# A change to a kernel

A Trainium2 kernel in raw Bass. Each change is traced through the code before it is run; then its result is given, and at the end why.

## The inputs

From the reference program:

~~~python
D_MODEL = 1024
BATCH = 1
SEQ = 256
DEPTH = 2
SSM_WIDTH = D_MODEL // 2
SSM_GROUP = 16
SSM_GROUPS = SSM_WIDTH // SSM_GROUP
SSM_STATE = 64
ATTN_WIDTH = D_MODEL - SSM_WIDTH
ATTN_HEAD_DIM = 64
ATTN_HEADS = ATTN_WIDTH // (2 * ATTN_HEAD_DIM)
IN_COLS = SSM_WIDTH + 3 * ATTN_WIDTH
D_FF = 2752
N_EXPERTS = 8
TOP_K = 2
D_FF_EXPERT = 3584
N_DENSE = (DEPTH + 1) // 2
N_MOE = DEPTH // 2
Q_BLOCK = 128
NORM_EPS = 1e-6
STEP_MIN = 1e-3
STEP_MAX = 1e-1
kernel_name = "hymba_style_s5_diffattn_moe_encoder"
~~~

The reference program's inputs, by name, type and shape:

~~~text
x: float32 [1, 256, 1024]
g_mix: float32 [2, 1024]
w_in: float32 [2, 1024, 2048]
ssm_lambda_re: float32 [2, 2, 32, 64]
ssm_lambda_im: float32 [2, 2, 32, 64]
ssm_log_step: float32 [2, 2, 32]
ssm_b_re: float32 [2, 2, 32, 64, 16]
ssm_b_im: float32 [2, 2, 32, 64, 16]
ssm_c_re: float32 [2, 2, 32, 16, 64]
ssm_c_im: float32 [2, 2, 32, 16, 64]
ssm_d: float32 [2, 512]
w_glu: float32 [2, 512, 512]
b_glu: float32 [2, 512]
g_ssm_out: float32 [2, 512]
lambda_q1: float32 [2, 64]
lambda_k1: float32 [2, 64]
lambda_q2: float32 [2, 64]
lambda_k2: float32 [2, 64]
g_subln: float32 [2, 128]
w_out: float32 [2, 1024, 1024]
g_ffn: float32 [2, 1024]
dense_w_gate: float32 [1, 1024, 2752]
dense_w_up: float32 [1, 1024, 2752]
dense_w_down: float32 [1, 2752, 1024]
w_router: float32 [1, 1024, 8]
b_router: float32 [1, 8]
moe_w_gate: float32 [1, 8, 1024, 3584]
moe_w_up: float32 [1, 8, 1024, 3584]
moe_w_down: float32 [1, 8, 3584, 1024]
g_final: float32 [1024]
~~~

## The kernel

This version passes the check below. Parts that the changes do not touch are left out, as marked.

~~~python
import math
from contextlib import ExitStack
import numpy as np
import concourse.bass as bass
from concourse import mybir
ALU = mybir.AluOpType
ACT = mybir.ActivationFunctionType
F32 = mybir.dt.float32
F32R = mybir.dt.float32r
I32 = mybir.dt.int32
U32 = mybir.dt.uint32
AX = mybir.AxisListType
P = 128
D = 1024
KT = D // P
SEQ = 256
TT = SEQ // P
DEPTH = 2
SW = 512
FT = SW // P
GROUP, STATE = 16, 64
NG = SW // GROUP
GP = NG // 2
# ... lines 24 to 26 left out
HEADS, HD = 4, 64
DFF, DFF_E, NE = 2752, 3584, 8
# ... lines 29 to 32 left out
RING = 6
AHEAD = 4
SKIP = 3
LENT = (2, 5)
PLACE = (0, 1, 4, 2, 3, 5)
CAP = P
EPS = 1e-6
ROUND = 1.5 * 2.0 ** 23
INV2PI = 1.0 / (2.0 * math.pi)
TWOPI = 6.283185
# ... lines 43 to 58 stand in the diff
        if at == i:
            work.append((f"zqkv{k}", "A"))
            if k == 0:
                work += [(f"loc{d}", "D") for d in range(2)]
# ... lines 63 to 79 stand in the diff
UL = len(UNITS)
FIRST = {}
for _i, (_s, _) in enumerate(UNITS):
    FIRST.setdefault(_s, _i)
# ... lines 84 to 87 left out
FULL = SEQ * 2 // (CAP + 1)
def unit(l, stage, k=0):
    return l * UL + FIRST[stage] + k
def emptied(u):
    who = UNITS[u % UL][1]
    return who, (u // UL) * sum(w == who for _, w in UNITS) + sum(w == who for _, w in UNITS[:u % UL + 1])
def bank(u):
    return RING0 + u % RINGN
def pieces_before(m):
    return 3 * NC_D + 3 * NC_E * m
def encoder(nc, x, consts, rows, params, bmat, cmat, dmat, wmix, wglu, wrouter, wffn, tokens, results, out):
    with ExitStack() as ctx:
        scope = [ctx]
        def sb(name, shape, dt=F32):
            return scope[0].enter_context(nc.sbuf_tensor(name, shape, dt))
        def sem(name):
            return ctx.enter_context(nc.semaphore(name))
        ps = ctx.enter_context(nc.psum_tensor("ps", [P, 8, 512], F32))
        X = sb("X", [P, TT, D])
# ... lines 107 to 113 stand in the diff
        over = sb("over", [1, NE + 1], I32)
        tg = sb("tg", [P, TT, NE, 2])
        gates = sb("gates", [P, NE])
        slot_row = sb("slot_row", [P, 1], U32)
        token_row = sb("token_row", [P, TT, 2], U32)
        col = sb("col", [P, 96])
        scope[0] = ExitStack()
        wsplit = sb("wsplit", [P, RING, 2, PIECE], F32R)
        wh, wl = ([wsplit[:, PLACE[i], k] for i in range(RING)] for k in range(2))
        xh = sb("xh", [P, KT, SEQ], F32R)
# ... lines 124 to 146 left out
        mixw = sb("mixw", [P, 2, KT, 512])
        cyt = sb("cyt", [P, KT + 2 * FT, SEQ])
        half = [hT[:, 4 * k:4 * k + 4].rearrange("p f t -> p (f t)") for k in range(2)]
        lent = raw[:, PLACE[LENT[0]]:PLACE[LENT[-1]] + 1].rearrange("p b n -> p (b n)")
        def part(at, *shape):
            names = "abcd"[:len(shape)]
            sizes = dict(zip(names, shape))
            flat = lent[:, at * SEQ:at * SEQ + math.prod(shape) * SEQ]
            return flat.rearrange(f"p ({' '.join(names)} t) -> p {' '.join(names)} t", **sizes)
# ... lines 156 to 164 stand in the diff
        qT, kT = qk[:, 0], qk[:, 1]
        wg = qk[:].rearrange("p a (f b) t -> p (a f) (b t)", b=2)
        cat, yt, th = cyt[:, 0:KT], cyt[:, KT:KT + FT], cyt[:, KT + FT:KT + 2 * FT]
        bt = cyt[:].rearrange("p (k r) (d m) -> p k r d m", k=PAIRS, d=2)
# ... lines 169 to 182 stand in the diff
        raw_full = [sem(f"raw_full{i}") for i in range(RING)]
        block = ctx.enter_context(nc.Block())
        def chunk(l, k):
            return 6 * l + k
# ... lines 187 to 223 left out
        def at_least(eng, what, n):
            if not isinstance(n, int) or n > 0:
                eng.wait_ge(s[what], n)
        @block.sync
# ... lines 228 to 234 stand in the diff
                if k >= 2:
                    sp.wait_ge(s["unit_done"], last_use(c - 2) + 1)
                sp.dma_start(mixw[:, c % 2], wmix[l, k]).then_inc(mix_full[c % 2], 16)
            def glu(l):
                sp.wait_ge(s["unit_done"], unit(l, f"map{HEADS - 1}.1") + 1)
                sp.dma_start(wg, wglu[l]).then_inc(s["in_glu"], 16)
            def spread_u(l):
                sp.wait_ge(s["u_zero"], l + 1)
                sp.wait_ge(s["emptied_act"], emptied(unit(l, "zu", 1))[1])
                for q in range(4):
                    for j in range(2):
                        to = 64 * (q % 2) + 32 * j
                        sp.dma_start(ush[to:to + 32, q // 2:PAIRS:2, j:j + NCH],
                                     uT[32 * q:32 * q + 32, :, j * NCH:(j + 1) * NCH]).then_inc(s["in_ush"], 16)
                for q in range(4):
                    for j in range(2):
                        to = 64 * (q % 2) + 32 * (1 - j)
                        sp.dma_start(usw[to:to + 32, q // 2:PAIRS:2, :],
                                     uT[32 * q:32 * q + 32, :, j * NCH:(j + 1) * NCH]).then_inc(s["in_usw"], 16)
            def gather_y(l, ft):
                sp.wait_ge(s["g_ready"], FT * l + ft + 1)
                if ft == 0:
                    sp.wait_ge(s["in_ush"], 128 * (l + 1))
                    sp.wait_ge(s["in_usw"], 128 * (l + 1))
                for b in range(2):
                    for a in range(2):
                        for j in range(2):
                            at, to = 64 * a + 32 * j, 32 * (2 * b + a)
                            sp.dma_start(yq[to:to + 32, ft, j * NCH:(j + 1) * NCH],
                                         th[at:at + 32, ft, b * NCH:(b + 1) * NCH]).then_inc(s["in_yq_last" if ft == FT - 1 else "in_yq"], 16)
            def mixer(l, ahead, returned):
# ... lines 266 to 272 stand in the diff
                mix(l, 2)
                spread_u(l)
                mix(l, 3)
                for slot, index in ahead:
                    load(slot, index, None)
# ... lines 278 to 283 left out
                sp.wait_ge(s["c_done"], GP * (l + 1))
# ... lines 285 to 287 left out
            def load(slot, index, free):
                if free is not None:
                    sp.wait_ge(s["lo_done"], free)
                src = wffn[index] if isinstance(index, int) else wffn[bass.ds(index, 1)].rearrange("a p n -> p (a n)")
                sp.dma_start(raw[:, PLACE[slot]], src).then_inc(raw_full[slot], 16)
            first = [((q + SKIP) % RING, q) for q in range(RING)]
            mixer(0, [f for f in first if f[0] not in LENT], [f for f in first if f[0] in LENT])
            sp.dma_start(wr[:], wrouter).then_inc(s["in_wr"], 16)
# ... lines 296 to 304 left out
            sp.dma_start(results[NOROW:NOROW + 1], rows[0:1, 2 * D:3 * D]).then_inc(s["y_out"], 16)
            sp.wait_ge(s["piece_done"], base)
# ... lines 307 to 310 left out
            sp.wait_ge(s["tables_ready"], 1)
            m = sp.alloc_register("sp_pass")
            sp.reg_mov(m, NE)
            with sp.Fori(0, NE) as e:
                flag = sp.value_load(over[0:1, bass.ds(e, 1)], min_val=0, max_val=1)
                with sp.If(flag > 0):
                    n = sp.snap(m, min_val=NE, max_val=2 * NE)
                    with sp.Fori(0, 3 * NC_E // RING) as g:
# ... lines 319 to 321 left out
                    sp.reg_add(m, m, 1)
            for t in range(TT):
                sp.wait_ge(s["final_ready"], t + 1)
                sp.dma_start(out[:, t], hn[:, t]).then_inc(s["out_done"], 16)
# ... lines 326 to 331 stand in the diff
                    b = i % 2
                    pool.wait_ge(s["scanned"], n + 1)
                    if n >= 2:
                        pool.wait_ge(s["c_done"], n - 1)
                    nc.gpsimd.tensor_tensor(ro[:, b, 0], st[:, n % 3], trig[:, n % 3, 0:1, :].to_broadcast([P, 2, SEQ]),
# ... lines 337 to 343 left out
            pool.dma_start(ybuf[:], rows[:, 0:D]).then_inc(s["gain_in"], 16)
            pool.wait_ge(s["hn_out"], TT)
            pool.dma_start(tokens.rearrange("(p t) d -> p t d", t=TT), hn[:]).then_inc(s["in_tokens"], 16)
            pool.wait_ge(s["in_tokens"], 16)
            def fetch(dst, table, row):
                return pool.indirect_dma_start(dst, None, table, bass.IndirectOffsetOnAxis(row, 0))
            for e in range(1, NE):
                pool.wait_ge(s["meta_out"], e + 1)
                pool.wait_ge(s["gathered"], e)
                fetch(half[0], tokens, slot_row[:]).then_inc(s["in_rows"], 16)
            pool.wait_ge(s["gathered"], NE)
            pool.wait_ge(s["lists_ready"], 1)
            pool.wait_ge(s["y_out"], 16 * NE)
            for t in range(TT):
                if t:
                    pool.wait_ge(s["result_added"], 2 * t)
                for k in range(2):
                    fetch(half[k], results, token_row[:, t, k:k + 1]).then_inc(s["in_results"], 16)
            pool.wait_ge(s["result_added"], 2 * TT)
            pool.dma_start(half[0], rows[:, D:2 * D]).then_inc(s["final_gain"], 16)
        @block.scalar
        def _(act):
            chain = [0]
            def link(ins):
                chain[0] += 1
                ins.then_inc(s["act_chain"], 1)
                act.wait_ge(s["act_chain"], chain[0])
            def full(u):
                act.wait_ge(s["unit_done"], u + 1)
# ... lines 373 to 390 left out
            def norm_empty(l, stage, gain):
                for k in (1, 3):
# ... lines 393 to 397 left out
                    ins.then_inc(s["emptied_act"], 1)
            def phases(l, i):
# ... lines 400 to 403 left out
                for d in range(2):
                    turn = small[:, 4, 2 * i + d:2 * i + d + 1]
                    c = slice(d * NCH, (d + 1) * NCH)
                    nc.scalar.activation(phase[:, 0, c], cst[:, C_T:C_T + NCH], ACT.Copy, scale=turn)
                    ins = nc.scalar.activation(phase[:, 1, c], cst[:, C_T:C_T + NCH], ACT.Identity, bias=col[:, 17:18],
                                               scale=turn)
                chain[0] += 1
                ins.then_inc(s["act_chain"], 1)
            def nearest(l, i):
                act.wait_ge(s["act_chain"], chain[0])
                if GP * l + i >= 2:
                    act.wait_ge(s["trig_ready"], GP * l + i - 1)
                nc.scalar.activation(turns[:, i % 2], phase[:], ACT.Copy, bias=ROUND).then_inc(s["phase_ready"], 1)
            def trigs(l, i, between=None):
# ... lines 418 to 421 left out
                nc.scalar.activation(trig[:, n % 3, 0], turns[:, i % 2, 1], ACT.Sin, scale=-TWOPI)
                if between:
                    between()
                nc.scalar.activation(trig[:, n % 3, 1], turns[:, i % 2, 0], ACT.Sin, scale=-TWOPI)
                nc.scalar.activation(trig[:, n % 3, 2], turns[:, i % 2, 0], ACT.Sin,
                                     scale=TWOPI).then_inc(s["trig_ready"], 1)
            def gelu_tanh(l, ft):
                act.wait_ge(s["gin"], FT * l + ft + 1)
# ... lines 430 to 446 stand in the diff
                    full(u)
                    nc.scalar.activation(cat[:, FT + h], ps[:, bank(u), 0:SEQ], ACT.Copy, scale=col[:, 15:16])
                    nc.scalar.activation(osq[:, h // 2, h % 2], ps[:, bank(u), 0:SEQ],
                                         ACT.Square).then_inc(s["emptied_act"], 1)
            def upper(stack, j, g):
                q, slot = stack.piece(j, g), stack.slot(j)
                act.wait_ge(raw_full[slot], stack.loads(j, g))
                at_least(act, "piece_done", q - (RING - 1))
                nc.scalar.activation(wh[slot], raw[:, PLACE[slot]], ACT.Copy).then_inc(s["hi_done"], 1)
            def stream(stack, nt, more, hooks=None, middle=None):
                w = nt * P
                def hidden_upper(c, g):
                    act.wait_ge(s["turned"], stack.chunk(c, g) + 1)
                    nc.scalar.activation(hidh[:, :, 0:w], ps[:, 6, 0:2 * w].rearrange("p (a t) -> p a t", a=2),
                                         ACT.Copy).then_inc(s["hid_hi"], 1)
                def step(j, g, kind, c):
# ... lines 463 to 470 left out
                    if kind == "B":
                        k = stack.chunk(c, g)
                        act.wait_ge(s["piece_done"], stack.piece(j, g) + 1)
# ... lines 474 to 481 left out
                        ins.then_inc(s["silu_done"], 1)
# ... lines 483 to 485 left out
            for l in range(DEPTH):
# ... lines 487 to 491 left out
                nc.scalar.activation(small[:, 0], pr[:, Q_LS:Q_LS + ST], ACT.Exp).then_inc(s["small_act"], 1)
# ... lines 493 to 495 left out
                nc.scalar.activation(col[:, 12:14], col[:, 10:12], ACT.Exp).then_inc(s["small_act"], 1)
                act.wait_ge(s["small_dve"], 2 * l + 2)
                nc.scalar.activation(small[:, 5:7], small[:, 7:9], ACT.Sin, scale=-TWOPI).then_inc(s["small_act"], 1)
                if l == 0:
                    act.wait_ge(s["in_cst"], 16)
                phases(l, 0)
                nearest(l, 0)
                for k in range(2):
                    u = unit(l, "zu", k)
                    full(u)
                    nc.scalar.activation(uT[:, 2 * k:2 * k + 2, :], ps[:, bank(u)].rearrange("p (a t) -> p a t", a=2),
                                         ACT.Copy).then_inc(s["emptied_act"], 1)
                for k in range(PAIRS):
                    u = unit(l, "bt", k)
                    full(u)
                    nc.scalar.activation(bw[:, k], ps[:, bank(u)].rearrange("p (r d m) -> p r d m", r=2, d=2),
                                         ACT.Copy).then_inc(s["emptied_act"], 1)
                phases(l, 1)
                trigs(l, 0, lambda: nearest(l, 1))
                for i in range(STEPS):
                    if i + 2 < GP:
                        phases(l, i + 2)
                        trigs(l, i + 1, lambda: nearest(l, i + 2))
                    elif i + 1 < GP:
                        trigs(l, i + 1)
                    for k in range(6):
                        if ZQKV_AT[k] != i - 1:
                            continue
                        u = unit(l, f"zqkv{k}")
# ... lines 525 to 540 stand in the diff
                    if i % 4 == 1 and 1 < i < GP + 2:
                        gelu_tanh(l, i // 4 - 1)
                stack = Stack(None if l == 0 else 0)
                act.wait_ge(s["c_done"], GP * (l + 1))
                upper(stack, 0, 0)
                upper(stack, 1, 0)
                for k in range(2):
                    u = unit(l, "glu", k)
                    full(u)
                    for j in range(2):
                        f = 2 * k + j
                        ins = nc.scalar.activation(th[:, f], ps[:, bank(u), j * 256:j * 256 + 256], ACT.Tanh,
                                                   bias=col[:, 20 + f:21 + f], scale=0.25)
                    ins.then_inc(s["emptied_act"], 1)
                act.wait_ge(s["gss_done"], l + 1)
                nc.scalar.activation(col[:, 32:34], ps[:, 2, 0:TT], ACT.Sqrt, bias=col[:, 19:20],
                                     scale=1.0 / SW).then_inc(s["gss_root"], 1)
                ffn_squares(l)
                if l == 0:
                    for k in range(4):
                        u = unit(l, "fnorm", k)
                        full(u)
                        for j in range(2):
                            f = 2 * k + j
                            ins = nc.scalar.activation(xh[:, f], ps[:, bank(u), j * 256:j * 256 + 256], ACT.Copy,
                                                       scale=par[:, l, Q_GFFN + f:Q_GFFN + f + 1])
                        ins.then_inc(s["xh_part"], 1)
                    act.wait_ge(s["xl_part"], 4)
                    nc.scalar.activation(col[:, 90:91], col[:, 17:18], ACT.Copy).then_inc(s["emptied_act"], 2)
# ... lines 570 to 577 left out
            nc.scalar.activation(col[:, 44:46], col[:, 40:42], ACT.Exp).then_inc(s["ex_done"], 1)
            def gather(m):
                act.wait_ge(s["gathered"], m + 1)
                nc.scalar.activation(xh[:, :, 0:CAP], ps[:, 4:6].rearrange("p b (a t) -> p (b a) t", a=4),
                                     ACT.Copy).then_inc(s["xh_done"], 1)
# ... lines 583 to 587 left out
            def ship(p):
                act.wait_ge(s["acc_act"], p + 1)
                act.wait_ge(s["acc_dve"], p + 1)
                to = results[p * CAP:(p + 1) * CAP] if isinstance(p, int) else results[bass.ds(p * CAP, CAP)]
# ... lines 592 to 626 left out
        def _(dve):
            chain = [0]
            def link(ins):
                chain[0] += 1
                ins.then_inc(s["dve_chain"], 1)
                dve.wait_ge(s["dve_chain"], chain[0])
            def full(u):
                dve.wait_ge(s["unit_done"], u + 1)
            ts, tt, stt = nc.vector.tensor_scalar, nc.vector.tensor_tensor, nc.vector.scalar_tensor_tensor
# ... lines 636 to 673 left out
            def scalars(l):
# ... lines 675 to 681 left out
                nc.vector.reduce_sum(col[:, 10:12], trig[:, 0, 0, 0:2 * HD].rearrange("p (a d) -> p a d", a=2),
                                     axis=AX.X).then_inc(s["small_dve"], 1)
# ... lines 684 to 755 left out
            def local(l):
                dve.wait_ge(s["in_d"], 16 * (l + 1))
                for d in range(2):
                    u = unit(l, f"loc{d}")
                    full(u)
                    for a in range(2):
                        at, to = 64 * a + 32 * d, 64 * a + 32 * (1 - d)
# ... lines 763 to 771 left out
            def gelu_in(l, ft):
                dve.wait_ge(s["c_done"], GP * l + 4 * (ft + 1))
# ... lines 774 to 778 left out
            def gelu_out(l, ft):
                dve.wait_ge(s["gtanh"], FT * l + ft + 1)
                stt(th[:, ft], th[:, ft], 1.0, ps[:, 2 + ft % 2, 0:SEQ], ALU.add, ALU.mult).then_inc(s["g_ready"], 1)
            def rotate_in(l, i):
# ... lines 783 to 791 left out
                tt(bu, bu, trig[:, n % 3, 0:1, :].to_broadcast([P, 2, SEQ]), ALU.mult).then_inc(s["bu_turned"], 1)
# ... lines 793 to 797 left out
            def scan(l, i):
# ... lines 799 to 802 left out
                for d in range(2):
                    decay = small[:, 16, 2 * i + d:2 * i + d + 1].to_broadcast([P, NCH])
                    for r in range(2):
                        c = r * SEQ + d * NCH
                        ins = nc.vector.tensor_tensor_scan(st[:, n % 3, r, d * NCH:(d + 1) * NCH], decay,
                                                           ps[:, i % 2, c:c + NCH], 0.0, ALU.mult, ALU.add)
                ins.then_inc(s["scanned"], 1)
# ... lines 810 to 851 stand in the diff
                tt(wl[slot], raw[:, PLACE[slot]], wh[slot].bitcast(F32), ALU.subtract).then_inc(s["lo_done"], 1)
            def stream(stack, nt, more, hooks=None, middle=None):
                w = nt * P
                def hidden_lower(c, g):
# ... lines 856 to 858 left out
                def step(j, g, kind, c):
# ... lines 860 to 867 left out
                    if kind == "B":
                        k = stack.chunk(c, g)
                        dve.wait_ge(s["silu_done"], k + 1)
# ... lines 871 to 879 left out
            for l in range(DEPTH):
# ... lines 881 to 886 left out
                turn_b(l)
                fold_c(l)
                if l == 0:
                    dve.wait_ge(s["in_cst"], 16)
# ... lines 891 to 896 stand in the diff
                        scan(l, i)
                    if i + 2 < GP:
                        fracs(l, i + 2)
# ... lines 900 to 914 stand in the diff
                        gelu_out(l, i // 4 - 1)
                stack = Stack(None if l == 0 else 0)
                lower(stack, 0, 0)
                lower(stack, 1, 0)
                for k in range(2):
                    dve.wait_ge(s["emptied_act"], emptied(unit(l, "glu", k))[1])
                    f = slice(2 * k, 2 * k + 2)
                    link(stt(yt[:, f], th[:, f], 1.0, yq[:, f], ALU.add, ALU.mult))
                    for f in range(2 * k, 2 * k + 2):
                        ins = ts(cat[:, f], yt[:, f], par[:, l, Q_GSSM + f:Q_GSSM + f + 1], None, ALU.mult)
                    ins.then_inc(s["cat_ready"], 1)
# ... lines 926 to 930 left out
                for k in range(4):
# ... lines 932 to 934 left out
                    xs = X[:, t, (k % 2) * 512:(k % 2) * 512 + 512]
                    stt(xs, ps[:, bank(u)], col[:, 92 + t:93 + t], xs, ALU.mult, ALU.add).then_inc(s["emptied_dve"], 1)
# ... lines 937 to 939 left out
                else:
# ... lines 941 to 949 left out
                    nc.vector.memset(col[:, 62:63], 0.0).then_inc(s["emptied_dve"], 2)
                ffn_scale(l)
                if l == 0:
# ... lines 953 to 955 left out
                    for t in range(TT):
# ... lines 957 to 960 left out
                        xs = X[:, t].rearrange("p (a n) -> p a n", a=2)
# ... lines 962 to 1002 left out
            def full_experts():
# ... lines 1004 to 1006 left out
                for k in range(FULL):
                    least = col[0:1, 57 + k:58 + k]
                    link(nc.vector.tensor_reduce(least, key, axis=AX.X, op=ALU.min))
                    if k < FULL - 1:
                        link(ts(rt[0:1, 3, 0], key, least, None, ALU.is_gt))
                        link(tt(key, key, rt[0:1, 3, 0], ALU.mult))
                    else:
                        link(ts(least, least, 256.0, 8.0 * 273, ALU.mult, ALU.add))
                link(stt(col[0:1, 58:59], col[0:1, 58:59], 16.0, col[0:1, 57:58], ALU.mult, ALU.add))
# ... lines 1016 to 1022 stand in the diff
                at = rt[:, 6]
                link(ts(tmp, e8, -1.0, None, ALU.is_lt))
                link(ts(lg, at, float(CAP), None, ALU.is_lt))
                link(tt(tmp, tmp, lg, ALU.mult))
                link(stt(lg, e8, float(CAP), at, ALU.mult, ALU.add))
                link(ts(lg, lg, float(CAP), None, ALU.add))
                link(tt(tmp, tmp, lg, ALU.mult))
                for k, chosen in enumerate((oh0, oh1)):
# ... lines 1031 to 1033 left out
                nc.vector.tensor_copy(token_row[:].rearrange("p t k -> p k t"),
                                      col[:, 40:44].rearrange("p (k t) -> p k t", k=2)).then_inc(s["lists_ready"], 1)
            def meta_out(m):
                dve.wait_ge(s["meta_done"], m + 1)
                if not isinstance(m, int) or m >= 2:
                    dve.wait_ge(s["in_rows"], 16 * (m - 1))
                nc.vector.tensor_copy(slot_row[:], ps[:, 7, 0:1])
                nc.vector.tensor_copy(gates[:, one(m)], ps[:, 7, 1:2]).then_inc(s["meta_out"], 1)
            def add_results(t):
                dve.wait_ge(s["in_results"], 32 * (t + 1))
                for k in range(2):
                    tt(X[:, t], X[:, t], half[k], ALU.add).then_inc(s["result_added"], 1)
# ... lines 1046 to 1059 left out
            def gather(m):
                dve.wait_ge(s["xh_done"], m + 1)
                tt(xl[:, :, 0:CAP], ps[:, 4:6].rearrange("p b (a t) -> p (b a) t", a=4),
                   xh[:, :, 0:CAP].bitcast(F32), ALU.subtract).then_inc(s["xl_done"], 1)
            def add(m):
                for k in range(2 * TT):
                    dve.wait_ge(s["scattered"], 2 * TT * (m - LAST) + (k + 1))
                    xs = X[:, k // 2, (k % 2) * 512:(k % 2) * 512 + 512]
# ... lines 1068 to 1127 left out
        def _(pe):
            mm = nc.tensor.matmul
# ... lines 1130 to 1163 left out
            def turn_b(l):
                pe.wait_ge(s["lamb_ready"], l + 1)
                for k in range(PAIRS):
                    u = unit(l, "bt", k)
                    free(u)
                    for r in range(2):
                        for d in range(2):
                            at = (2 * r + d) * P
# ... lines 1172 to 1185 left out
            def local(l, d):
# ... lines 1187 to 1193 left out
                ins.then_inc(s["unit_done"], 1)
            def outputs(l, i):
# ... lines 1196 to 1198 left out
                if i % 4 == 0 and FT * l + ft >= 2:
                    pe.wait_ge(s["g_ready"], FT * l + ft - 1)
# ... lines 1201 to 1203 left out
                for d in range(2):
                    for r in range(2):
# ... lines 1206 to 1208 left out
                        ins = mm(ps[q:q + 64, 2 + ft % 2, c:c + NCH], cw[:, r, 2 * i + d, :], a, start=False,
                                 stop=(d == 1 and r == 1), tile_position=(0, q))
                ins.then_inc(s["c_done"], 1)
            def attention(l, stage):
                u, h = unit(l, stage), int(stage.split(".")[0][-1])
                free(u)
                if stage[:3] == "map":
# ... lines 1216 to 1251 stand in the diff
                if fs[0] == 0:
                    free(u)
                for f in fs:
                    for j in range(2):
                        n = 2 * k + j
                        ins = mm(ps[:, bank(u), j * 256:j * 256 + 256], wg[:, f, n * P:(n + 1) * P], yq[:, f],
                                 start=(f == 0 and j == 0), stop=(f == FT - 1 and j == 1))
                if fs[-1] == FT - 1:
                    ins.then_inc(s["unit_done"], 1)
            def output(l, k, fs):
# ... lines 1262 to 1268 left out
                if fs[-1] == FT - 1:
                    ins.then_inc(s["unit_done"], 1)
            def zqkv(l, k):
# ... lines 1272 to 1276 left out
                else:
# ... lines 1278 to 1282 left out
                    ins.then_inc(s["unit_done"], 1)
            def stream(stack, nt, after_d0=None, middle=None):
                halves = ((xh, wh), (xl, wh), (xh, wl))
                def turn(c, g):
# ... lines 1287 to 1292 left out
                def step(j, g, kind, c):
# ... lines 1294 to 1299 left out
                    if kind == "D":
                        pe.wait_ge(s["hid_lo"], k + 1)
                        first, last = j == 4 and isinstance(g, int) and g == 0, j == 3 * stack.n - 1
# ... lines 1303 to 1305 left out
                        for a, t in order:
                            for i, (x2, w2) in enumerate(((hidh, wh), (hidl, wh), (hidh, wl))):
                                for n in range(2):
                                    at = a * D + n * 512
# ... lines 1310 to 1461 left out
def constants():
# ... lines 1463 to 1471 left out
    c[:, C_E8:C_E8 + 16] = np.tile(np.arange(NE) - NE, 2)
    return c
def kernel(**inputs):
# ... lines 1475 to 1539 left out
    results = nc.dram_tensor("results", (NOROW + 1, D), F32).ap()
    out = nc.dram_tensor("y_out", (P, TT, D), F32, kind="ExternalOutput").ap()
# ... lines 1542 to 1544 left out
~~~

## The check

Each version is built for the chip and then run in the instruction-level simulator with its race detector on. The run must end, and the outputs must be finite and agree with the reference within bounds. A version can fail by a data race, a semaphore race, a deadlock, NaN or inf, wrong values, a read of memory that it has not written, or a refusal by the build. The simulator fills memory that was never written with NaN and refuses most reads of bytes that still belong to an earlier tile. The race detector takes semaphore waits and drains, with what follows from them, as order. Queue order serves between TensorE's matmuls and transposes, except in the row-tile case below; on another engine it does not order a compute instruction's write after an earlier compute instruction's read, whatever the distance. It also counts as data races, when nothing orders them, two engines on one PSUM bank and 32-partition quadrant, reads included; two matmuls from different row tiles of one tiling mode into one bank and quadrant; and two Pool instructions in which different Q7 cores both read or both write the same 16 partitions, the cores being counted from each operand's start partition. A wait on an engine's compute instruction covers its earlier compute instructions. Most reads of SBUF or PSUM bytes last written under another tensor's name are refused, padding included.

## Change 1, to the kernel above

~~~diff
--- before.py
+++ after.py
@@ -43,16 +43,17 @@
 GELU_C = math.sqrt(2.0 / math.pi)
 LINIT = [0.8 - 0.6 * math.exp(-0.3 * i) for i in range(DEPTH)]
 SLOPES = [2.0 ** (-8.0 * (h + 1) / HEADS) for h in range(HEADS)]
-C_ID, C_ONE, C_TRI, C_DIST, C_T, C_E8 = 0, 128, 256, 384, 896, 1024
+C_ID, C_ONE, C_TRI, C_T, C_E8, C_DIST = 0, 128, 256, 384, 512, 528
 C_N = 1040
 Q_GMIX, Q_GFFN, Q_D, Q_BGLU, Q_GSSM, Q_GSUB, Q_LRE, Q_LIM, Q_LS, Q_LQ, Q_BR = 0, 8, 16, 20, 24, 28, 29, 61, 93, 125, 381
 Q_N = Q_BR + NE
 ZQKV_AT = (0, 1, 3, 4, 6, 8)
 LOCAL_AT = 0
 HEAD_AT = [6, 8, 10, 12]
-T_EXP, T_PROBS, T_TURN, T_OUT = 2, 3, 4, 5
-ATN_AT = [HEAD_AT[2 * b + 1] + T_OUT + 1 for b in range(HEADS // 2)]
-STEPS = max(GP + 3, ATN_AT[-1] + 4)
+T_EXP, T_SUMS, T_DIAG, T_TURN, T_OUT = 1, 2, 3, 4, 5
+OMS_AT = [HEAD_AT[2 * b + 1] + T_OUT + 1 for b in range(HEADS // 2)]
+ATN_AT = [OMS_AT[0] + 2, OMS_AT[1] + 1]
+STEPS = max(GP + 3, ATN_AT[-1] + 3)
 def beside(i):
     work = []
     for k, at in enumerate(ZQKV_AT):
@@ -63,17 +64,16 @@
     for h in range(HEADS):
         at = i - HEAD_AT[h]
         if at == 0:
-            work += [(f"map{h}.{m}", "D") for m in range(2)]
+            work += [(f"map{h}.{m}", "A") for m in range(2)]
         elif at == T_TURN:
             work.append((f"turn{h}", "A"))
         elif at == T_OUT:
             work.append((f"head{h}", "A"))
-    for b, first in enumerate(ATN_AT):
-        if i == first:
+    for b in range(HEADS // 2):
+        if i == OMS_AT[b]:
             work.append((f"oms{b}", "A"))
-        if first <= i < first + 2:
-            n = 4 * (i - first)
-            work += [(f"atn{2 * b + k // 4}.{k % 4}", "D") for k in range(n, n + 4)]
+        if 0 <= i - ATN_AT[b] < 2:
+            work += [(f"atn{b}.{2 * (i - ATN_AT[b]) + k}", "D") for k in range(2)]
     return work
 UNITS = ([("norm", "D"), ("norm", "A")] * 2 + [("zu", "A")] * 2 + [("bt", "A")] * PAIRS
          + [w for i in range(STEPS) for w in beside(i)] + [("glu", "A")] * 2 + [("out", "D")] * 4 + [("fnorm", "D"), ("fnorm", "A")] * 2)
@@ -107,7 +107,8 @@
         hn = sb("hn", [P, TT, D])
         hT = sb("hT", [P, KT, SEQ])
         raw = sb("raw", [P, RING, PIECE])
-        cst = sb("cst", [P, C_N])
+        cst = sb("cst", [P, C_DIST])
+        exact = sb("exact", [P, P + TT * SEQ], F32R)
         par = sb("par", [P, DEPTH, Q_N])
         wr = sb("wr", [P, KT, NE])
         rt = sb("rt", [P, 8, TT, NE])
@@ -156,9 +157,9 @@
         ri2 = part(0, 2)
         st = part(2, 3, 2)
         ro = part(8, 2, 2, 2)
-        S = hn[:, 0].rearrange("p (m q t) -> p m q t", m=2, q=TT)
-        A = hn[:, 1].rearrange("p (h q t) -> p h q t", h=2, q=TT)
-        AT = hT[:, 0:4].rearrange("p (h k) t -> p h k t", h=2)
+        S = hn[:].rearrange("p h (m q t) -> p h m q t", m=2, q=TT)
+        AT = hT[:, 0:2]
+        diag = hT[:, 2:4].rearrange("p m (q t) -> p m q t", q=TT)
         osq = hT[:, 4:8].rearrange("p (k a) t -> p k a t", k=2)
         ctmp = lent.rearrange("p (r i n) -> p r i n", r=2, n=32)
         btmp = lent[:, 0:8 * SEQ].rearrange("p (r d k a h) -> p r d k a h", r=2, d=2, k=PAIRS, a=2)
@@ -169,14 +170,15 @@
         bth = cyt[:].rearrange("p (k r) (d a j h) -> p k r d a j h", k=PAIRS, d=2, a=2, j=2)
         ident = cst[:, C_ID:C_ID + P]
         ones = cst[:, C_ONE:C_ONE + P]
+        identr, distr = exact[:, 0:P], exact[:, P:P + TT * SEQ]
         names = """in_x0 in_x1 in_cst in_par in_b in_c in_glu in_wr out_done unit_done emptied_act emptied_dve act_chain
             dve_chain sumsq rstd hn_ready small_act small_dve cw_ready phase_ready frac_ready trig_ready bu_ready
             bu_read bu_turned ri_ready scanned summed c_done gin gtanh g_ready gss_done gss_root qs_ready
-            score_ready exp_done att_ready cat_ready hi_done lo_done piece_done xh_done xl_done silu_done
+            score_ready sums_ready diag_ready normed cat_ready hi_done lo_done piece_done xh_done xl_done silu_done
             hv_ready turned hid_hi hid_lo dense_added lg_done routed_exp ex_done picked weighed gathered wt_done
             wt_ready acc_act acc_dve scattered added mixer_done gain_in sel_ready pos_done tables_ready xh_ready
             final_ready products in_d u_zero in_ush in_usw lamb_ready in_yq in_yq_last in_id fsumsq frstd xh_part xl_part scale_ready dense_half
-            hn_out in_tokens tg_ready meta_done meta_out in_rows in_results y_out lists_ready
+            hn_out in_tokens tg_ready meta_done meta_out in_rows in_results y_out lists_ready in_exact
             result_added final_gain""".split()
         s = {n: sem(n) for n in names}
         mix_full = [sem(f"mix_full{i}") for i in range(2)]
@@ -228,7 +230,7 @@
         def _(sp):
             for t in range(TT):
                 sp.dma_start(X[:, t], x[:, t]).then_inc(s[f"in_x{t}"], 16)
-            sp.dma_start(cst[:, 0:C_DIST], consts[:, 0:C_DIST]).then_inc(s["in_id"], 16)
+            sp.dma_start(cst[:, 0:C_T], consts[:, 0:C_T]).then_inc(s["in_id"], 16)
             sp.dma_start(par[:], params).then_inc(s["in_par"], 16)
             def mix(l, k):
                 c = chunk(l, k)
@@ -266,7 +268,7 @@
                 mix(l, 0)
                 sp.dma_start(cyt[:], bmat[l]).then_inc(s["in_b"], 16)
                 if l == 0:
-                    sp.dma_start(cst[:, C_DIST:C_N], consts[:, C_DIST:C_N]).then_inc(s["in_cst"], 16)
+                    sp.dma_start(cst[:, C_T:C_DIST], consts[:, C_T:C_DIST]).then_inc(s["in_cst"], 16)
                 mix(l, 1)
                 sp.dma_start(cw[:], cmat[l]).then_inc(s["in_c"], 16)
                 sp.dma_start(loc[:], dmat[l]).then_inc(s["in_d"], 16)
@@ -326,6 +328,8 @@
             sp.wait_ge(s["out_done"], 16 * TT)
         @block.gpsimd
         def _(pool):
+            pool.dma_start(identr, consts[:, C_ID:C_ID + P]).then_inc(s["in_exact"], 16)
+            pool.dma_start(distr, consts[:, C_DIST:C_DIST + TT * SEQ]).then_inc(s["in_exact"], 16)
             for l in range(DEPTH):
                 for i in range(GP):
                     n = GP * l + i
@@ -430,17 +434,30 @@
                 nc.scalar.activation(th[:, ft], th[:, ft], ACT.Tanh, scale=GELU_C).then_inc(s["gtanh"], 1)
             def attention(l, h, at):
                 if at == T_EXP:
+                    if h >= 2:
+                        full(unit(l, f"turn{h - 2}"))
                     for m in range(2):
                         act.wait_ge(s["score_ready"], 2 * (HEADS * l + h) + m + 1)
+                        pb = ps[:, bank(unit(l, f"map{h}.{m}"))]
                         for q in range(TT):
                             c = 4 * (h % 2) + 2 * m + q
-                            ins = nc.scalar.activation(S[:, m, q], S[:, m, q], ACT.Exp, bias=col[:, 64 + c:65 + c],
+                            ins = nc.scalar.activation(S[:, h % 2, m, q], pb[:, q * SEQ:(q + 1) * SEQ], ACT.Exp,
+                                                       bias=col[:, 64 + c:65 + c], scale=-SLOPES[h],
                                                        accum_out=col[:, 72 + c:73 + c])
-                    ins.then_inc(s["exp_done"], 1)
+                        ins.then_inc(s["emptied_act"], 1)
+                elif at == T_DIAG:
+                    act.wait_ge(s["sums_ready"], HEADS * l + h + 1)
+                    if h:
+                        full(unit(l, f"turn{h - 1}"))
+                    for m in range(2):
+                        for q in range(TT):
+                            c = 80 + 4 * (h % 2) + 2 * m + q
+                            ins = nc.scalar.activation(diag[:, m, q], ident, ACT.Copy, scale=col[:, c:c + 1])
+                    ins.then_inc(s["diag_ready"], 1)
                 elif at == T_TURN:
                     u = unit(l, f"turn{h}")
                     full(u)
-                    nc.scalar.activation(AT[:, h % 2], ps[:, bank(u)].rearrange("p (k t) -> p k t", k=TT),
+                    nc.scalar.activation(AT, ps[:, bank(u)].rearrange("p (k t) -> p k t", k=TT),
                                          ACT.Copy).then_inc(s["emptied_act"], 1)
                 elif at == T_OUT:
                     u = unit(l, f"head{h}")
@@ -525,16 +542,21 @@
                         full(u)
                         pb = ps[:, bank(u)]
                         if k < 4:
-                            dst = (qT, kT)[k // 2][:, 2 * (k % 2):2 * (k % 2) + 2, :]
-                            nc.scalar.activation(dst, pb.rearrange("p (a t) -> p a t", a=2), ACT.Copy,
-                                                 scale=(HD ** -0.5 if k < 2 else 1.0)).then_inc(s["emptied_act"], 1)
+                            h = 2 * (k % 2)
+                            if k < 2:
+                                for a in range(2):
+                                    ins = nc.scalar.activation(qT[:, h + a], pb[:, a * SEQ:(a + 1) * SEQ], ACT.Copy,
+                                                               scale=-HD ** -0.5 / SLOPES[h + a])
+                            else:
+                                ins = nc.scalar.activation(kT[:, h:h + 2, :], pb.rearrange("p (a t) -> p a t", a=2), ACT.Copy)
+                            ins.then_inc(s["emptied_act"], 1)
                         else:
                             nc.scalar.activation(v[:, k - 4], pb, ACT.Copy).then_inc(s["emptied_act"], 1)
-                    if i - 1 in ATN_AT:
-                        b = ATN_AT.index(i - 1)
+                    if i - 1 in OMS_AT:
+                        b = OMS_AT.index(i - 1)
                         u = unit(l, f"oms{b}")
                         full(u)
-                        nc.scalar.activation(col[:, 24 + 4 * b:28 + 4 * b], ps[:, bank(u), 0:2 * TT], ACT.Sqrt,
+                        nc.scalar.activation(osq[:, b], ps[:, bank(u)].rearrange("p (a t) -> p a t", a=2), ACT.Sqrt,
                                              bias=col[:, 18:19], scale=1.0 / (2 * HD)).then_inc(s["emptied_act"], 1)
                     for h in range(HEADS):
                         attention(l, h, i - HEAD_AT[h])
@@ -810,42 +832,28 @@
             def score(l, h, m):
                 u = unit(l, f"map{h}.{m}")
                 full(u)
-                if HEADS * l + h:
-                    dve.wait_ge(s["att_ready"], HEADS * l + h)
-                dist = cst[:, C_DIST:C_DIST + TT * SEQ].rearrange("p (a t) -> p a t", a=TT)
-                stt(S[:, m], dist, -SLOPES[h], ps[:, bank(u)].rearrange("p (a t) -> p a t", a=TT),
-                    ALU.mult, ALU.add).then_inc(s["emptied_dve"], 1)
-                dve.wait_ge(s["emptied_dve"], emptied(u)[1])
-                c = 64 + 4 * (h % 2) + 2 * m
-                link(nc.vector.reduce_max(col[:, 34:36], S[:, m], axis=AX.X))
-                ts(col[:, c:c + 2], col[:, 34:36], -1.0, None, ALU.mult).then_inc(s["score_ready"], 1)
-            def attend(l, h):
-                b = h % 2
-                dve.wait_ge(s["exp_done"], HEADS * l + h + 1)
-                if h >= 2:
-                    dve.wait_ge(s["unit_done"], unit(l, f"turn{h - 2}") + 1)
-                link(nc.vector.reciprocal(col[:, 80:84], col[:, 72 + 4 * b:76 + 4 * b]))
-                link(ts(col[:, 82:84], col[:, 82:84], col[:, 14:15], None, ALU.mult))
-                for q in range(TT):
-                    ins = ts(A[:, b, q], S[:, 1, q], col[:, 82 + q:83 + q], None, ALU.mult)
-                link(ins)
-                for q in range(TT):
-                    ins = stt(A[:, b, q], S[:, 0, q], col[:, 80 + q:81 + q], A[:, b, q], ALU.mult, ALU.add)
-                ins.then_inc(s["att_ready"], 1)
+                c, least = 64 + 4 * (h % 2) + 2 * m, col[:, 34 + 2 * m:36 + 2 * m]
+                at_least(dve, "score_ready", 2 * (HEADS * l + h) + m - 1)
+                link(nc.vector.tensor_reduce(least, ps[:, bank(u)].rearrange("p (a t) -> p a t", a=TT), axis=AX.X, op=ALU.min))
+                ts(col[:, c:c + 2], least, SLOPES[h], None, ALU.mult).then_inc(s["score_ready"], 1)
+            def sums(l, h):
+                c = 4 * (h % 2)
+                dve.wait_ge(s["emptied_act"], emptied(unit(l, f"map{h}.1"))[1])
+                link(nc.vector.reciprocal(col[:, 80 + c:84 + c], col[:, 72 + c:76 + c]))
+                ts(col[:, 82 + c:84 + c], col[:, 82 + c:84 + c], col[:, 14:15], None, ALU.mult).then_inc(s["sums_ready"], 1)
+            def head_norm(l, b):
+                dve.wait_ge(s["emptied_act"], emptied(unit(l, f"oms{b}"))[1])
+                heads = cat[:, FT + 2 * b:FT + 2 * b + 2]
+                link(nc.vector.reciprocal(osq[:, b], osq[:, b]))
+                tt(heads, heads, osq[:, b], ALU.mult).then_inc(s["normed"], 1)
             def attention_out(l, b, at):
-                if at == 0:
-                    dve.wait_ge(s["emptied_act"], emptied(unit(l, f"oms{b}"))[1])
-                    link(nc.vector.reciprocal(col[:, 84 + 4 * b:88 + 4 * b], col[:, 24 + 4 * b:28 + 4 * b]))
-                for n in range(4 * at, 4 * at + 4):
-                    h, k = 2 * b + n // 4, n % 4
-                    u = unit(l, f"atn{h}.{k}")
+                for k in range(2 * at, 2 * at + 2):
+                    u = unit(l, f"atn{b}.{k}")
                     full(u)
-                    if h:
-                        dve.wait_ge(s["emptied_dve"], emptied(unit(l, f"atn{h - 1}.{k}"))[1])
-                    t = k // 2
-                    c = 84 + TT * h + t
-                    xs = X[:, t, (k % 2) * 512:(k % 2) * 512 + 512]
-                    stt(xs, ps[:, bank(u)], col[:, c:c + 1], xs, ALU.mult, ALU.add).then_inc(s["emptied_dve"], 1)
+                    if b:
+                        dve.wait_ge(s["emptied_dve"], emptied(unit(l, f"atn{b - 1}.{k}"))[1])
+                    xs = X[:, k // 2, (k % 2) * 512:(k % 2) * 512 + 512]
+                    tt(xs, xs, ps[:, bank(u)], ALU.add).then_inc(s["emptied_dve"], 1)
             def lower(stack, j, g):
                 dve.wait_ge(s["hi_done"], stack.piece(j, g) + 1)
                 slot = stack.slot(j)
@@ -891,6 +899,9 @@
                 fracs(l, 0)
                 fracs(l, 1)
                 for i in range(STEPS):
+                    for h in range(HEADS):
+                        if i == HEAD_AT[h] + T_SUMS:
+                            sums(l, h)
                     if i < GP:
                         rotate_in(l, i)
                         add_in(l, i)
@@ -900,15 +911,14 @@
                     if i == LOCAL_AT + 1:
                         local(l)
                     for h in range(HEADS):
-                        if i == HEAD_AT[h] + T_PROBS:
-                            attend(l, h)
-                    for h in range(HEADS):
                         if i == HEAD_AT[h] + 1:
                             score(l, h, 0)
                             score(l, h, 1)
-                    for b, first in enumerate(ATN_AT):
-                        if first < i <= first + 2:
-                            attention_out(l, b, i - first - 1)
+                    for b in range(HEADS // 2):
+                        if i == OMS_AT[b] + 1:
+                            head_norm(l, b)
+                        if 0 < i - ATN_AT[b] <= 2:
+                            attention_out(l, b, i - ATN_AT[b] - 1)
                     if i % 4 == 1 and 1 < i < GP + 2:
                         gelu_in(l, i // 4 - 1)
                     if i % 4 == 2 and 2 < i < GP + 3:
@@ -1016,7 +1026,7 @@
                 link(tt(col[0:1, 59:60], col[0:1, 59:60], col[0:1, 58:59], ALU.add))
                 nc.vector.tensor_copy(over[:, NE:NE + 1], col[0:1, 59:60]).then_inc(s["tables_ready"], 1)
             def token_tables():
-                ids = cst[:, C_DIST:C_DIST + TT * SEQ].rearrange("p (a t) -> p a t", a=TT)[:, :, 0:1]
+                ids = distr.bitcast(F32).rearrange("p (a t) -> p a t", a=TT)[:, :, 0:1]
                 nc.vector.tensor_copy(tg[:, :, :, 0], ids.to_broadcast([P, TT, NE]))
                 nc.vector.tensor_copy(tg[:, :, :, 1], gate).then_inc(s["tg_ready"], 1)
             def row_lists():
@@ -1216,36 +1226,39 @@
                     m = int(stage[-1])
                     if h == 0:
                         empty_wait(unit(l, "zqkv3"))
+                        pe.wait_ge(s["in_exact"], 32)
                     r = slice(HD * m, HD * m + HD)
                     for q in range(TT):
-                        ins = mm(ps[:, bank(u), q * 256:q * 256 + 256], qT[r, h, q * P:(q + 1) * P], kT[r, h, :],
-                                 start=True, stop=True)
+                        to = ps[:, bank(u), q * 256:q * 256 + 256]
+                        mm(to, identr, distr[:, q * SEQ:(q + 1) * SEQ], start=(q == 0), stop=False)
+                        ins = mm(to, qT[r, h, q * P:(q + 1) * P], kT[r, h, :], start=False, stop=(q == TT - 1))
                 elif stage[:4] == "turn":
-                    pe.wait_ge(s["att_ready"], HEADS * l + h + 1)
+                    pe.wait_ge(s["diag_ready"], HEADS * l + h + 1)
                     for kt in range(TT):
                         for q in range(TT):
-                            ins = nc.tensor.transpose(ps[:, bank(u), kt * 256 + q * P:kt * 256 + (q + 1) * P],
-                                                      A[:, h % 2, q, kt * P:(kt + 1) * P], ident)
+                            at = kt * 256 + q * P
+                            for m in range(2):
+                                ins = mm(ps[:, bank(u), at:at + P], S[:, h % 2, m, q, kt * P:(kt + 1) * P], diag[:, m, q],
+                                         start=(m == 0), stop=(m == 1))
                 elif stage[:4] == "head":
                     empty_wait(unit(l, "zqkv5"))
                     empty_wait(unit(l, f"turn{h}"))
                     for kt in range(TT):
-                        ins = mm(ps[:, bank(u), 0:SEQ], v[:, kt, h * P:(h + 1) * P], AT[:, h % 2, kt],
+                        ins = mm(ps[:, bank(u), 0:SEQ], v[:, kt, h * P:(h + 1) * P], AT[:, kt],
                                  start=(kt == 0), stop=(kt == TT - 1))
                 elif stage[:3] == "oms":
                     empty_wait(unit(l, f"head{2 * h + 1}"))
-                    for a in range(2):
-                        for t in range(TT):
-                            c = TT * a + t
-                            ins = mm(ps[:, bank(u), c:c + 1], osq[:, h, a, t * P:(t + 1) * P], ones[:, 0:1],
-                                     start=True, stop=True)
+                    ins = mm(ps[:, bank(u)], ones, osq[:, h], start=True, stop=True)
                 else:
                     k = int(stage[-1])
                     c, t = chunk(l, 4 + k % 2), k // 2
                     if h == 0 and k < 2:
                         mix_wait(pe, c)
-                    ins = mm(ps[:, bank(u), :], cat[:, FT + h, t * P:(t + 1) * P], mixw[:, c % 2, FT + h, :],
-                             start=True, stop=True)
+                    pe.wait_ge(s["normed"], HEADS // 2 * l + h + 1)
+                    for a in range(2):
+                        f = FT + 2 * h + a
+                        ins = mm(ps[:, bank(u), :], cat[:, f, t * P:(t + 1) * P], mixw[:, c % 2, f, :],
+                                 start=(a == 0), stop=(a == 1))
                 ins.then_inc(s["unit_done"], 1)
             def glu(l, k, fs):
                 u = unit(l, "glu", k)
~~~

### Trace

1. The diff in order.
 - Constants: C_DIST moves to 528, and T_EXP, T_SUMS, T_DIAG, T_TURN, T_OUT become 1, 2, 3, 4, 5. OMS_AT is new, and ATN_AT and STEPS change.
 - `beside`: map units go from "D" to "A"; atn units go from four per head to four per pair of heads.
 - Buffers: `cst` shrinks to 528 columns. `exact` is new, [P, 640] F32R. S spans both halves of `hn`; AT and `diag` use `hT[:, 0:4]`; A goes.
 - Semaphores: `sums_ready`, `diag_ready`, `normed` and `in_exact` are new; `exp_done` and `att_ready` go.
 - SP: the constant loads are split at C_T. Pool: two DMAs fill `exact`.
 - ACT: the exp reads PSUM and increments `emptied_act` per map. The diag step is new, q is scaled per head, and Sqrt writes `osq`.
 - DVE: `score` takes a minimum; `sums` and `head_norm` are new; `attention_out` adds.
 - DVE loop: `sums` is placed at the start of a step. `token_tables` reads `distr`.
 - PE: maps accumulate distance plus qk, turns multiply by diag, oms sums into a full bank, and atn accumulates two heads.

2. Constants. SP writes 0:384 and then 384:528, which holds C_T (384..511) and C_E8 (512..527), all inside the 528 columns. `distr` takes source columns 528:1040, which is 512 wide. A float32r destination always casts according to the Trainium skill's DMA page, and casting needs the Pool queue, which is used. PE waits `in_exact` at 32, both DMAs complete. Small integers and an identity survive the rounding. The buffers grow by 2560 − 2048 = 512 bytes. These places close.

3. Map accumulation. For q=0 the first matmul has start=True and clears the bank; the qk matmul adds. For q=1, columns 256:512 have clear bits, so the distance overwrites and qk adds. No start follows in that bank, so the partial sums of q=0 survive. The identity matmul uses all 128 rows and the qk one uses 64 rows, a different tiling mode. Within one map the row tile r is fixed, so the map's own matmuls do not bring two row tiles of one mode into its bank.

4. Scale. PSUM holds dist − qk/(sqrt(HD)·slope). The exp uses scale −slope, giving qk/sqrt(HD) − slope·dist. The bias is slope·min, the negated row maximum. The values agree with the old formula.

5. Unit order. `emptied(u)` counts the "A" units up to u in UNITS, so ACT must empty them in that order. With HEAD_AT = 6, 8, 10, 12:
 - step 6: zqkv4, map0.0, map0.1
 - step 8: zqkv5, map1.0, map1.1
 - step 10: turn0, map2.0, map2.1
 - step 11: head0
 - step 12: turn1, map3.0, map3.1
 - step 13: head1
 - step 14: turn2, oms0

6. ACT order, first trips. At i=7 ACT empties zqkv4 (ZQKV_AT equals i−1) and then runs `attention(l, 0, 1)`, giving map0.0 and map0.1. At i=9 it empties zqkv5, map1.0, map1.1. Both match UNITS, so `sums(l, 0)` at step 8 and `sums(l, 1)` at step 10 wait for the right increments.

7. ACT order, middle trip. At i=10 `attention(l, 0, 4)` empties turn0; call the count N. At i=11 the loop over h is ascending: h=0 has at=5, T_OUT, so head0 makes N+1; h=1 has at=3 and increments only `diag_ready`; h=2 has at=1, so map2.0 makes N+2 and map2.1 makes N+3. UNITS instead assigns map2.0 = N+1, map2.1 = N+2, head0 = N+3. Does any consumer depend on the difference?

8. `sums(l, 2)` runs at DVE step 12 and waits `emptied(unit(l, "map2.1"))[1]`, which is N+2. ACT reaches N+2 when map2.0's exp completes. The exps of map2.1 write `accum_out` into columns 74 and 75, and the reciprocal reads 72:76. Does another DVE wait cover them? `fracs(l, 13)` at DVE step 11 takes its phases from `nearest(l, 13)`, which ACT issues before its attention calls in step 11. `score_ready` is DVE's own. No printed wait reaches map2.1's exp, so the read of columns 74:76 is unordered with the write.

9. The bank side. RING0 and RINGN are in left-out lines. If the ring is the four banks 4 to 7, map3.0 is five units after turn0 and reuses map2.0's bank; `free` on it would wait N+1, which head0's emptying meets before map2.0's exp has read the bank. turn1, ahead of it on PE, needs only diag of h=1, issued earlier in ACT step 11. That would be a second race of the same kind, subject to the unseen constants.

10. Last trips. At i=13 ACT empties head1 before map3.0 and map3.1, while UNITS has the maps first, so `sums(l, 3)` repeats the fault. At i=15 ACT empties oms0 and then head2, which matches. The counts realign after each head, so the totals stay right and no deadlock follows from the mismatch.

11. Remaining places. `diag` for h waits turn h−1, which has read it. S of h waits turn h−2. `head_norm` waits oms, then PE waits `normed` before atn; for b=1 that is 2l+2, correct. The atn accumulation starts and stops properly. Sqrt writes `osq[:, b]` after oms has read it.

12. Forecast: the build and the arithmetic look sound, but the emptying counts for map2 and map3 are shifted by one by head0 and head1. The wait in `sums` then leaves map2.1's accumulator columns unordered between ACT and DVE on every schedule. The race detector should report a data race, there or on a reused bank.

Verdict before the run: it fails with a data race (chance of passing: 5 in 100).

### Result

The version failed with a data race.

~~~text
PsumBankConflict: PSUM bank conflict (core 0): PE WRITE(ps) and the earlier Activation READ(ps) both use PSUM bank 7, partitions 0-31, and nothing orders them: the earlier instruction is Activation instruction #164 and engine PE is only synchronized with Activation instructions through #162.
Prior Instruction I-1002 : ACT Activation out=[dt.float32@hn_set+256:[[2048, 128], [1, 256]], dt.float32@col_set+73:[[96, 128], [1, 1]]] in=[dt.float32@ps_set+3840:[[4096, 128], [1, 256]], dt.float32@col_set+65:[[96, 128], [1, 1]], -0.015625, 0] func=ActivationFunctionType.Exp  update:S[emptied_act]++1
Current Instruction I-4673 :  PE Matmult wait:S[emptied_act]>=24 out=[dt.float32@ps_set+3584:[[4096, 128], [1, 256]]] in=[dt.float32r@exact_set+128:[[640, 128], [1, 256]], dt.float32r@exact_set:[[640, 128], [1, 128]]] start_tensor_calc=True stop_tensor_calc=False tile_size=(128, 128) tile_position=(0, 0) 
~~~

## Trying a fix

Step 9 found it: scale -0.015625 and hn_set+256 mark map2.0's second exp on bank 7; PE's wait at 24, likely map3.0's free, is met by head0's emptying. Visiting heads in descending order empties maps before the head, as UNITS counts, which also cures steps 8 and 10.

~~~diff
--- before.py
+++ after.py
@@ -559,5 +559,5 @@
                         nc.scalar.activation(osq[:, b], ps[:, bank(u)].rearrange("p (a t) -> p a t", a=2), ACT.Sqrt,
                                              bias=col[:, 18:19], scale=1.0 / (2 * HD)).then_inc(s["emptied_act"], 1)
-                    for h in range(HEADS):
+                    for h in reversed(range(HEADS)):
                         attention(l, h, i - HEAD_AT[h])
                     if i % 4 == 1 and 1 < i < GP + 2:
~~~

ACT now empties turn0, map2.0, map2.1, head0, then turn1, map3.0, map3.1, head1, as UNITS lists them; oms0 still precedes head2. The later maps' scores do not need the head emptied after them, so no cycle appears. Every total is unchanged and no memory is added. The remaining risk is a fault in the norm or atn steps, beyond the point where the first run stopped. Chance of passing: 84 in 100.

The patched version passed the check.

The run confirms that the patched order passes; it was not run on a chip. The patch cures the fault at map2 and map3 alike, with no wait added. Within step 11, the diag of head 1 and the emptying of head0 now come behind map2's exps. Calling the wait `map3.0`'s free rested on left-out lines.

## Why change 1 failed

The rule comes from the code: a wait for a count from `emptied` covers its unit by itself only if that unit's increment comes no later than that count, which holds for every unit when the engine increments in `UNITS` order. Before the change the maps were "D" units emptied by DVE in `score`, so a head's emptying could not stand in for a map's.

By the Trainium skill's PSUM page, a TensorE write and a ScalarE read overlapping in one bank and quadrant collide on a chip too.

The trace in hindsight. Step 7 decided it, and step 9 followed it to the pair that the run reported, subject to a ring size in left-out lines. Step 8's race in `sums` was ranked first; the message does not show it, and it rests partly on left-out DVE waits. In the patched version N+2 is map2.1's own increment, so that wait covers columns 74 and 75. Step 10's repeat at i=13 is gone too. Step 2's claim that rounding spares the constants was not traced; the passing run agrees with it in the simulator.

To carry over. When a change adds units to a counting semaphore or reorders them, list the engine's increments per step in issue order and compare them with the order the count function assumes, especially in steps where stages of different heads meet.
